# A change to a kernel

A Trainium2 kernel in Tile. Each change is traced through the code before it is run; then its result is given, and at the end why.

## The inputs

From the reference program:

~~~python
D_MODEL = 1024
BATCH = 1
SEQ = 256
DEPTH = 2
PLE_DIM = 256
D_FF = 2816
NORM_EPS = 1e-6
NEG_INF = -1e30
NUM_BUCKETS = 32
MAX_DISTANCE = 128
A_HEADS = 4
A_HEAD_DIM = 64
A_QBLOCK = 128
B_HEADS = 8
B_GROUPS = 2
B_REP = B_HEADS // B_GROUPS
B_HEAD_DIM = 64
B_CMP_LEN = 32
B_CMP_STRIDE = 16
B_CMP_HIDDEN = 256
B_SEL_BLOCK = 64
B_SEL_TOPK = 16
B_WINDOW = 512
B_QBLOCK = 64
B_SEL_FORCE = 1e6
C_HEADS = 8
C_GROUPS = 2
C_REP = C_HEADS // C_GROUPS
C_HEAD_DIM = 64
C_WINDOW = 128
C_QBLOCK = 128
A_WIDTH = A_HEADS * 2 * A_HEAD_DIM
B_WIDTH = B_HEADS * B_HEAD_DIM
B_KV = B_GROUPS * B_HEAD_DIM
C_WIDTH = C_HEADS * C_HEAD_DIM
C_KV = C_GROUPS * C_HEAD_DIM
N_BIAS_HEADS = A_HEADS + B_HEADS + C_HEADS
IN_SPLITS = (A_WIDTH, A_WIDTH, A_WIDTH,
             B_WIDTH, B_KV, B_KV, B_KV, B_KV, B_KV, B_KV, 3 * B_HEADS,
             C_WIDTH, C_KV, C_KV,
             D_MODEL, D_MODEL, D_MODEL)
kernel_name = "hybrid_diff_nsa_swa_macaron_trunk"
def setup_inputs(seed: int = 0) -> dict:
    key = jax.random.key(seed)
    ks = jax.random.split(key, 20)
    def nrm(k, shape, scale):
        return jax.random.normal(k, shape, jnp.float32) * scale
    return {
        'x': nrm(ks[0], (BATCH, SEQ, D_MODEL), 1.0),
        'p': nrm(ks[1], (DEPTH, BATCH, SEQ, PLE_DIM), 1.0),
        'norm_g': 1.0 + nrm(ks[2], (DEPTH, 4, D_MODEL), 0.05),
        'ffn1_wi': nrm(ks[3], (DEPTH, D_MODEL, 2 * D_FF), D_MODEL ** -0.5),
        'ffn1_wo': nrm(ks[4], (DEPTH, D_FF, D_MODEL), D_FF ** -0.5),
        'w_in': nrm(ks[5], (DEPTH, D_MODEL, D_IN), D_MODEL ** -0.5),
        'diff_lambda': nrm(ks[6], (DEPTH, 4, A_HEAD_DIM), 0.1),
        'diff_subln': 1.0 + nrm(ks[7], (DEPTH, 2 * A_HEAD_DIM), 0.05),
        'nsa_cmp_pos': nrm(ks[8], (DEPTH, 2, B_CMP_LEN, B_HEAD_DIM), 0.1),
        'nsa_cmp_w1': nrm(ks[9], (DEPTH, 2, B_CMP_LEN * B_HEAD_DIM, B_CMP_HIDDEN), (B_CMP_LEN * B_HEAD_DIM) ** -0.5),
        'nsa_cmp_w2': nrm(ks[10], (DEPTH, 2, B_CMP_HIDDEN, B_HEAD_DIM), B_CMP_HIDDEN ** -0.5),
        'swa_sinks': nrm(ks[11], (DEPTH, C_HEADS), 0.5),
        'w_branch': nrm(ks[12], (DEPTH, 3, A_WIDTH, D_MODEL), A_WIDTH ** -0.5),
        'w_out': nrm(ks[13], (DEPTH, D_MODEL, D_MODEL), D_MODEL ** -0.5),
        'ffn2_wi': nrm(ks[14], (DEPTH, D_MODEL, 2 * D_FF), D_MODEL ** -0.5),
        'ffn2_wo': nrm(ks[15], (DEPTH, D_FF, D_MODEL), D_FF ** -0.5),
        'w_ple': nrm(ks[16], (DEPTH, PLE_DIM, D_MODEL), PLE_DIM ** -0.5),
        'w_ple_gate': nrm(ks[17], (DEPTH, D_MODEL, D_MODEL), D_MODEL ** -0.5),
        'rel_bias': nrm(ks[18], (NUM_BUCKETS, N_BIAS_HEADS), 0.5),
        'final_norm': 1.0 + nrm(ks[19], (D_MODEL,), 0.05),
    }
def setup_inputs(seed=0):
    import zlib
    import numpy as np
    out = dict(_drawn_inputs(seed))
    spreads = {}
    factors = {'nsa_cmp_pos': 3.125, 'swa_sinks': 6.608}
    for name, (base, spread) in spreads.items():
        noise = np.random.default_rng([zlib.crc32(name.encode()), seed]).standard_normal(out[name].shape)
        drawn = base * np.exp(spread * noise) if base else spread * noise
        out[name] = jnp.asarray(drawn.astype(out[name].dtype))
    for name, factor in factors.items():
        out[name] = (out[name] * factor).astype(out[name].dtype)
    return out
~~~

## The kernel

This version passes the check below. Parts that the changes do not touch are left out, as marked.

~~~python
import math
from contextlib import ExitStack
import numpy as np
import concourse.bass as bass
import concourse.tile as tile
from concourse import mybir
from concourse._compat import with_exitstack
F32 = mybir.dt.float32
F32R = mybir.dt.float32r
U16 = mybir.dt.uint16
AF = mybir.ActivationFunctionType
ALU = mybir.AluOpType
AX = mybir.AxisListType
D, SEQ, DEPTH = 1024, 256, 2
PLE, DFF = 256, 2816
EPS = 1e-6
NEG = -1e30
NT = SEQ // 128
NK = D // 128
NF = DFF // 128
FG = DFF // 256
BUCKETS, MAXDIST = 32, 128
NB = 20
REV = 384
SUB = 1024
SKEW = 8
AHEAD = 2
RAWS = 4
# ... lines 29 to 35 stand in the diff
LEFT = 2
APART = ((0, 1), ())
WAIT = 8
# ... lines 39 to 45 stand in the diff
    c = [12 + 4 * g + 2 * pr + par for g in range(2) for par in range(2) for pr in range(2)]
    return a + b + c
def _in_columns():
    sizes = [512, 512, 512, 512, 128, 128, 128, 128, 128, 128, 24, 512, 128, 128, 1024, 1024, 1024]
    names = "aq ak av bq bkc bvc bks bvs bkw bvw bg cq ck cv ga gb gc".split()
    at, pos = {}, 0
    for n, s in zip(names, sizes):
        at[n] = np.arange(pos, pos + s)
        pos += s
    gates = at["bg"].reshape(2, 2, 2, 3).transpose(3, 0, 2, 1).reshape(-1)
    cols = {
        "A0": np.concatenate([at["aq"][:256], at["ak"][:256]]),
        "A1": np.concatenate([at["aq"][256:], at["ak"][256:]]),
        "A2": at["av"],
        "Bk": np.concatenate([at["bkc"], at["bvc"], at["bks"], at["bkw"]]),
        "Bv": np.concatenate([at["bvs"], at["bvw"], gates]),
        "Bq": at["bq"],
        "Ck": np.concatenate([at["ck"], at["cv"]]),
        "Cq": at["cq"],
    }
    for b in "abc":
# ... lines 67 to 72 left out
def _stream(i, x):
# ... lines 74 to 85 left out
    def branch(b):
        for c in range(2):
            n = f"g{'abc'[b]}{c}"
            yield n, _subs(win[:, cols[n]], 2)
            yield f"br{b}{c}", _subs(x["w_branch"][i, b][:, 512 * c:512 * c + 512], 2)
    yield from ffn("f", x["ffn1_wi"][i], x["ffn1_wo"][i])
    for n in ("A0", "A1", "A2", "Ck", "Cq", "Bk", "Bq"):
        yield n, _subs(win[:, cols[n]], SUB // len(cols[n]))
    yield "w1", np.concatenate([_subs(x["nsa_cmp_w1"][i, kv], 4) for kv in range(2)], 0)
    yield from branch(0)
    yield from branch(2)
    yield from branch(1)
    for c in range(2):
        yield f"wo{c}", _subs(x["w_out"][i][:, 512 * c:512 * c + 512], 2)
    yield from ffn("F", x["ffn2_wi"][i], x["ffn2_wo"][i])
# ... lines 101 to 104 left out
def _layout(x):
    cols = _in_columns()
    xt = x["x"].reshape(NT, 128, NK, 128).transpose(0, 3, 2, 1).reshape(NT, 128, D)
# ... lines 108 to 113 left out
    return {
        "x": x["x"].reshape(SEQ, D),
        "xt": xt,
        "wbv": np.stack([x["w_in"][i][:, cols["Bv"]].reshape(NK, 128, 280).transpose(1, 0, 2).reshape(128, -1)
# ... lines 118 to 121 left out
        "ngt": g.reshape(-1, NK, 128).transpose(2, 0, 1).reshape(128, -1),
# ... lines 123 to 154 left out
class Flow:
    def __init__(self):
        self.lanes = {}
    def start(self, side, pace, lane=0):
        self.lanes.setdefault(lane, [[], 0.0])[0].append((side, pace))
        return side
    def step(self, lane):
        if next(lane[0][0][0], self) is self:
            lane[0].pop(0)
    def tick(self, work=1.0):
        for lane in self.lanes.values():
            if lane[0]:
                lane[1] += lane[0][0][1] * work
                while lane[1] >= 1.0 and lane[0]:
                    lane[1] -= 1.0
                    self.step(lane)
    def join(self, side, ready=lambda: False):
        while not ready() and any(s is side for lane in self.lanes.values() for s, _ in lane[0]):
            for lane in self.lanes.values():
                if lane[0]:
                    self.step(lane)
@with_exitstack
def trunk(ctx: ExitStack, tc: tile.TileContext, a: dict, out: bass.AP, index: list):
    nc = tc.nc
    PS = bass.MemoryType.PSUM
    flow = Flow()
    base = ctx.enter_context(tc.tile_pool(name="base", bufs=1))
# ... lines 182 to 195 left out
    def blk(name):
        return base.tile([128, 2, NK, 128], F32R, tag="blk", bufs=6, name=name)
# ... lines 198 to 201 left out
    def split(hi, lo, src, scale=None):
        if scale is None:
            nc.scalar.activation(hi, src, AF.Copy)
            sub(lo, src, hi.bitcast(F32))
        else:
            nc.scalar.activation(hi, src, AF.Copy, scale=scale)
            nc.vector.scalar_tensor_tensor(lo, src, scale, hi.bitcast(F32), op0=ALU.mult, op1=ALU.subtract)
# ... lines 209 to 218 left out
    class Weights:
        def __init__(self, width, pieces, per, push=True, apart=()):
            self.width, self.per, self.pieces, self.apart = width, per, pieces, apart
            self.tiles, self.at = [None] * len(pieces), [None] * len(pieces)
            if push:
                for j in range(len(pieces)):
                    self.push(j)
        def push(self, j):
            self.at[j] = len(queue)
            queue.append(lambda: self.tiles.__setitem__(j, load(*self.pieces[j], 2 if self.at[j] < 2 else 1, j in self.apart)))
        def __call__(self, k):
            j = k // self.per
            fetch(self.at[j] + AHEAD + 1)
            hi, lo = self.tiles[j]
            s = slice((k % self.per) * self.width, (k % self.per + 1) * self.width)
            return hi[:, s], lo[:, s]
# ... lines 235 to 239 left out
    class Seven:
# ... lines 241 to 247 left out
        def begin(self):
            f, first = self.src["12"]
            p, y = where[self.i, f][0] + first, self.y()
# ... lines 251 to 256 left out
        def fill(self, n):
            f, first = self.src[n]
            self.raw[n] = []
            for j in range(self.count):
                raw = base.tile([128, SUB], F32, tag="raw", bufs=RAWS, name="raw")
                nc.sync.dma_start(raw, a["wst"][where[self.i, f][0] + first + j])
# ... lines 263 to 268 left out
        def make(self, n):
# ... lines 270 to 272 left out
            elif n not in self.raw:
                self.fill(n)
            self.tiles[n] = []
            for raw in self.raw[n]:
                hi = base.tile([128, SUB], F32R, tag="wh", bufs=WBUFS, name="wh")
                lo = base.tile([128, SUB], F32R, tag="wl", bufs=WBUFS, name="wl")
                split(hi, lo, raw)
# ... lines 280 to 287 left out
    def load(src, n, parts=1, apart=False):
        raw = base.tile([128, SUB], F32, tag="raw", bufs=RAWS, name="raw")
        if apart:
            both = base.tile([128, 2, SUB], F32R, tag="blk", bufs=6, name="wb")
            hi, lo = both[:, 0], both[:, 1]
# ... lines 293 to 295 left out
        for p in range(parts):
            s = slice(p * n // parts, (p + 1) * n // parts)
            nc.sync.dma_start(raw[:, s], src[:, s])
            split(hi[:, s], lo[:, s], raw[:, s])
            if between:
                between.pop()()
        return hi, lo
    where, pos = {}, 0
    for i, n, c in index:
        where[i, n] = (pos, c)
        pos += c
    def streamed(i, name, width, push=True, apart=()):
        p, c = where[i, name]
        return Weights(width, [(a["wst"][p + j], SUB) for j in range(c)], SUB // width, push, apart)
    def last_product(lhs, nk, done, name, w):
        def run():
            for t, s in ((0, slice(0, 512)), (1, slice(0, 256)), (1, slice(256, 512))):
                ps = mm_bank(f"{name}{t}")[:, s]
                for k in range(nk):
                    wh, wl = w(k)
                    xh, xl = lhs(t, k)
# ... lines 317 to 323 stand in the diff
                for t, k in ((0, step), (1, step - skew)):
                    if 0 <= k < nk:
                        wh, wl = w(k)
                        if k == 0:
                            ps[t] = product_bank(f"{name}{t}")
                        xh, xl = lhs(t, k)
                        mul3(ps[t][:, :w.width], xh, xl, wh, wl, k == 0, k == nk - 1)
# ... lines 331 to 337 stand in the diff
            self.row = row
            self.stat = [stats[:, row, t, :] for t in range(NT)]
            self.T = [None] * NT
            self.kept = None
        def keep(self):
            self.kept = base.tile([128, NT, NK, 128], F32, tag="blk", bufs=6, name="xg")
        def turned(self, t, k, src, pin=False):
            if self.T[t] is None:
                self.T[t] = blk("nT")
            T, n = self.T[t], src.shape[-1] // 128
            g = ngt[:, self.row, k:k + n]
            if self.row % 2 == 0 and self.row < 4 * DEPTH:
                if self.kept is None:
                    self.keep()
                scaled = self.kept[:, t, k:k + n, :]
            else:
                scaled = stage("scaled")[:, :128 * n].rearrange("p (m q) -> p m q", q=128)
            ins = [nc.vector.tensor_tensor(scaled, src.rearrange("p (m q) -> p m q", q=128), g[:, :, None].to_broadcast([128, n, 128]), op=ALU.mult),
                   nc.scalar.activation(T[:, 0, k:k + n, :], scaled, AF.Copy)]
            if pin:
                for x in ins:
                    tc.keep_in_program_order(x)
            sub(T[:, 1, k:k + n, :], scaled, T[:, 0, k:k + n, :].bitcast(F32))
        def turn_late(self, t):
            collect = turn_by_dma(current[0], h[:, t, :512], 4)
            def side():
# ... lines 364 to 368 left out
            flow.start(side(), 1.0, ("nt", t))
# ... lines 370 to 389 left out
        def lhs(self, t, k):
            return self.T[t][:, 0, k, :], self.T[t][:, 1, k, :]
    def residual(norm, c, scale, final=False):
        s = slice(512 * c, 512 * c + 512)
        def done(t, ps):
# ... lines 395 to 397 left out
            elif c == 0 and norm.row % 2:
                norm.turn_late(t)
            else:
                norm.turn(t, c)
            norm.square(t, c)
            if c == 1:
                norm.finish(t)
        return done
    def residual_last(norm, scale):
        def done(t, x, s):
            o = slice(512 + s.start, 512 + s.stop)
            st = norm.stat[t]
# ... lines 410 to 420 left out
            else:
                norm.finish(t)
            finished(t, s.start, norm.r(t))
        return done
    last = []
    def finish(t, start, stop):
        if not last:
            last.append(base.tile([128, SUB], F32, tag="raw", bufs=RAWS, name="gfin"))
            nc.sync.dma_start(last[0], rows(a["gfin"], [[1, D]]))
            last.append(base.tile([128, NT, D], F32, tag="blk", bufs=6, name="hg"))
        gfin, hg = last
        nc.vector.tensor_tensor(hg[:, t, start:stop], h[:, t, start:stop], gfin[:, start:stop], op=ALU.mult)
    def finished(t, extra, r):
        gfin, hg = last
# ... lines 435 to 444 left out
    def turn_by_dma(pool, src, m):
# ... lines 446 to 450 left out
        def collect(late, whole=None):
            whole = stage("whole") if whole is None else whole
# ... lines 453 to 456 left out
    def ffn(i, n, norm, after, aside=None):
# ... lines 458 to 466 left out
        def collect(t, upto=0):
            for entry in [e for e in pending[t] if e[1] <= upto or e[0] <= now[0]]:
                pending[t].remove(entry)
                _, first, m, whole = entry
                kept = None
                if first == SPLIT:
# ... lines 473 to 475 left out
                split(gT[t][:, 0, first:first + m, :], gT[t][:, 1, first:first + m, :], whole(now[0] > len(ahead) - 6, kept))
        def opened_by(f, t, x):
            held[f // 2, t] = pool.tile([128, 512], F32, tag="gated", bufs=5, name="gated")
            m = 256 if f == FG - 1 else 512
            nc.scalar.activation(held[f // 2, t][:, :m], x[:, :m], AF.Silu, scale=norm.r(t))
# ... lines 481 to 484 left out
        def gated(f, t, x):
            if f % 2 == 0:
                opened_by(f, t, x)
            if f % 2 or f == FG - 1:
                closed(f, t, x)
# ... lines 490 to 492 left out
        def combine():
            xs = norm.kept
            both = [blk("xs") for _ in range(2)]
            made = {}
            def one(n, x, y, op):
                made[n] = stage("sum").rearrange("p (m q) -> p m q", q=128)
                nc.vector.tensor_tensor(made[n], x, y, op=op)
                z = both[(n - 1) // 2]
                k = slice(4 * ((n - 1) % 2), 4 * ((n - 1) % 2) + 4)
                split(z[:, 0, k], z[:, 1, k], made[n])
# ... lines 503 to 517 left out
        def plain(f, w):
            ps = [None] * NT
            for j in range(4):
                for t in range(NT):
                    if j == 0:
                        ps[t] = product_bank(f"ff{t}")
                    for k in (2 * j, 2 * j + 1):
                        mul3(ps[t], *norm.lhs(t, k), *w(k), k == 0, k == NK - 1)
                    if j == 3:
                        with tc.high_priority(offset=150):
                            gated(f, t, ps[t])
                yield
        def seven(fa, fb, w):
            def times(ps, lhs, name, start):
                for k, (wh, wl) in enumerate(w(name)):
                    mul3(ps, *lhs(k), wh, wl, start and k == 0, k == 3, skip_group_check=True)
# ... lines 534 to 539 left out
            times(p1, lambda k: norm.lhs(0, k), "11", True)
# ... lines 541 to 552 left out
            with tc.high_priority(offset=150):
                gated(fb, 0, plus("c12", u, p2))
# ... lines 555 to 557 left out
            with tc.high_priority(offset=150):
                gated(fb, 1, plus("c22", u, p7))
            yield
            times(p1, lambda k: norm.lhs(0, 4 + k), "21", False)
            with tc.high_priority(offset=150):
                gated(fa, 0, p1)
            yield
            times(p7, lambda k: norm.lhs(1, 4 + k), "t4", False)
            with tc.high_priority(offset=150):
                gated(fa, 1, plus("c21", v, p7))
# ... lines 568 to 577 left out
        def lines():
# ... lines 579 to 592 left out
            first = groups[1][0][1]
            groups[1] = iter(groups[1])
            at, line, w = [0, 0], [None] * 2, [None] * 2
            for j, kind in enumerate(kinds):
                if j == (6 if aside else 2):
                    queue.append(first.begin)
                if at[kind] == 0:
                    if kind:
                        g, w[1] = next(groups[1])
                        line[1] = seven(g[1], g[0], w[1])
                    else:
                        g = next(groups[0])
                        w[0] = streamed(i, f"{n}{g}", 512, False)
                        line[0] = plain(g, w[0])
                w[kind].push(order[at[1]] if kind else at[0])
                at[kind] = (at[kind] + 1) % (7 if kind else 4)
                yield line[kind]
        def outer():
            inner = [k for k in range(NF) if not SPLIT <= k < SPLIT + 4]
            plain = [streamed(i, f"{n}o{c}", 512, False) for c in range(2)]
# ... lines 613 to 624 left out
            for c in range(2):
                for step in range(len(inner) + SKEW):
                    if step < len(inner) and inner[step] % 2 == 0:
                        plain[c].push(inner[step] // 2)
                    if step in beside[c]:
                        if c:
                            plain[c].push(SPLIT // 2 + 1)
                        else:
                            parted.push(beside[c][step])
            ps = [[None] * NT for _ in range(2)]
            part, s2 = {}, {}
            def token_sums():
# ... lines 637 to 639 left out
                def one(m, x, y, op):
# ... lines 641 to 643 left out
                    split(z[:, 0, k], z[:, 1, k], made[m])
# ... lines 645 to 649 left out
            def times(o, lhs, ws, start, stop):
                for k, (wh, wl) in enumerate(ws):
                    mul3(o, *lhs(k), wh, wl, start and k == 0, stop and k == 1, skip_group_check=True)
# ... lines 653 to 655 left out
            norm_half = norm.half
            def extra(name):
                if name == "11":
                    part["p1"] = y_bank("p1")
                    times(part["p1"], lambda k: gathered(0, SPLIT + k), parted("11"), True, True)
                    part["v"] = pool.tile([128, 512], F32, tag="v", bufs=1, name="v")
                    nc.scalar.activation(part["v"], part["p1"], AF.Copy)
                    add(0, 0, part["p1"])
                elif name == "t1":
                    part["p5"] = tp_bank("p5")
                    times(part["p5"], s2[1], parted("t1"), True, True)
                elif name == "t2":
                    p6, v = tp_bank("p6"), part["v"]
                    times(p6, s2[2], parted("t2"), True, True)
                    nc.vector.tensor_tensor(v, v, p6, op=ALU.add)
                    part["u"] = pool.tile([128, 512], F32, tag="gated", bufs=5, name="u")
                    nc.vector.tensor_tensor(part["u"], v, part["p5"], op=ALU.add)
                    add(0, 1, part["u"])
                elif name == "t3":
                    p7, u, v = tp_bank("p7"), part["u"], part["v"]
# ... lines 676 to 680 left out
                elif name == "21":
                    times(ps[0][0], lambda k: gathered(0, SPLIT + 2 + k), parted("21"), False, False)
                elif name == "t4":
                    times(ps[0][1], lambda k: gathered(1, SPLIT + 2 + k), parted("t4"), False, False)
                elif name == "22":
                    times(ps[1][0], s2[4], [plain[1](SPLIT + 2 + k) for k in range(2)], False, False)
            def run(c):
                done = after(c)
                def go():
                    for step in range(len(inner) + SKEW):
                        if c == 0 and step == 2:
# ... lines 692 to 694 left out
                        for t, x in ((0, step), (1, step - SKEW)):
                            if 0 <= x < len(inner):
# ... lines 697 to 699 left out
                                if x == len(inner) - 1:
                                    with tc.high_priority(offset=150):
                                        done(t, ps[c][t])
                                flow.tick()
                        if step in beside[c]:
                            extra(beside[c][step])
                return go
            return [run(c) for c in range(2)]
        def beside():
            if not steps:
                steps.append(aside(pool))
            next(steps[0])
        steps, ahead = [], list(lines())
        def products():
            make = combine()
            for at, line in enumerate(ahead):
# ... lines 716 to 719 left out
                if at < 4:
                    next(make)
                next(line)
# ... lines 723 to 731 left out
    def attention(i, norm, after):
# ... lines 733 to 743 left out
        def toT(dst, t, blocks, srcs):
# ... lines 745 to 748 left out
            split(dst[:, 0, blocks, ts], dst[:, 1, blocks, ts], v)
        turning = []
        def late_T(name, dst, t, n, sb):
            if name not in TURNS:
                return toT(dst, t, slice(0, n), [sb[:, 128 * k:128 * k + 128] for k in range(n)])
            collect = turn_by_dma(pool, sb, n)
            def side():
# ... lines 756 to 758 left out
                split(dst[:, 0, :n, ts], dst[:, 1, :n, ts], collect(name in ON_DVE))
                yield
            turning.append(flow.start(side(), 1.0, ("qt", name, t)))
        def turned_all():
            while turning:
                flow.join(turning.pop(0))
# ... lines 765 to 788 left out
        def softmax(p, ps, bias, sink=None):
            n = len(ps)
            st = pool.tile([128, 32], F32, tag="st", bufs=4, name="st")
            for j in range(n):
                low = 3.0e38 if sink is None else sink[:, j:j + 1]
# ... lines 794 to 799 left out
        def turned(blocks):
# ... lines 801 to 804 left out
            split(T[:, 0, :n], T[:, 1, :n], ps[:, :n * 128].rearrange("p (j q) -> p j q", q=128))
            return T
        def pipelined(units, first, second):
            last = None
            for u in list(units) + [None]:
                if u is not None:
                    state = yield from first(u)
                if last is not None:
                    yield from second(*last)
                last = None if u is None else (u, state)
        def band(first):
            b = pool.tile([128, 4, 256], F32, tag="band", bufs=2, name="band")
            read_band(b, first)
# ... lines 818 to 820 left out
        qk, va, yA = [None] * 2, [None], [None] * NT
        def done_a(m):
            def done(t, ps):
# ... lines 824 to 826 left out
                nc.scalar.activation(sb[:, :256], ps[:, :256], AF.Copy, scale=norm.eighth(t))
                nc.vector.tensor_scalar(sb[:, 256:], ps[:, 256:], norm.r(t), None, op0=ALU.mult)
                late_T(f"A{m}", qk[m], t, 4, sb)
            return done
        def done_av(t, ps):
            if t == 0:
                va[0] = blk("va").rearrange("p x (t k) e -> p x t (k e)", t=2)
            split(va[0][:, 0, t], va[0][:, 1, t], ps, norm.r(t))
        def attend_a():
            bnd = band(0)
            def first(u):
                m, t = u
                nk = 128 * (t + 1)
                s = scores("s", qk[m], [0, 1], t, lambda x, r, k: qk[m][r, x, 2 + k, :nk])
# ... lines 841 to 843 left out
                for st in softmax([p[:, j, :nk] for j in range(4)], [s[j // 2][:, j % 2, :nk] for j in range(4)],
                                  [back(bnd[:, 2 * m + j % 2], nk) for j in range(4)]):
# ... lines 846 to 848 left out
                for x in range(2):
                    nc.vector.tensor_scalar(p[:, 2 + x, :nk], p[:, 2 + x, :nk], st[:, 10 + x:11 + x], None, op0=ALU.mult)
                    nc.vector.scalar_tensor_tensor(p[:, x, :nk], p[:, x, :nk], st[:, 8 + x:9 + x], p[:, 2 + x, :nk],
# ... lines 852 to 854 left out
            def second(u, p):
# ... lines 856 to 874 left out
                if m == 0:
                    yA[t] = y_tile("yA")
                ps = tp_bank("yt")
                transposes(ps, [y[:, x * 128:x * 128 + 128] for x in range(2)])
                split(yA[t][:, 0, 2 * m:2 * m + 2], yA[t][:, 1, 2 * m:2 * m + 2],
                      ps[:, :256].rearrange("p (k q) -> p k q", k=2), sg[:, i:i + 1])
                yield
            yield from pipelined([(m, t) for m in range(2) for t in range(NT)], first, second)
        kB, qB, vB, half, sig = [None], [None], [None], [None], [None] * NT
        def done_bk(t, ps):
# ... lines 885 to 887 left out
            for c in range(2):
# ... lines 889 to 891 left out
                nc.scalar.activation(dst[:, :, 0, :], src, AF.Copy, scale=norm.r(t))
# ... lines 893 to 901 left out
                else:
                    late_T("Bk", kB[0], t, 4, sb)
        def values(v, ps, scale):
            o = v.rearrange("p g (x d) -> p g x d", x=2)
            split(o[:, :, 0], o[:, :, 1], ps.rearrange("p (g d) -> p g d", d=64), scale)
        def done_bv(t, ps):
            if t == 0:
                vB[0] = pool.tile([128, 2, NT, 2, 128], F32R, name="vB")
            for s in range(2):
                values(vB[0][:, s, t], ps[:, 128 * s:128 * s + 128], norm.r(t))
            sig[t] = pool.tile([128, 24], F32, name=f"sig{t}")
            nc.scalar.activation(sig[t], ps[:, 256:280], AF.Tanh, scale=norm.half(t))
            nc.vector.tensor_scalar(sig[t], sig[t], 0.5, 0.5, op0=ALU.mult, op1=ALU.add)
        def done_q(dst, name):
            def done(t, ps):
                if t == 0:
                    dst[0] = heads(name)
                sb = stage()
                nc.scalar.activation(sb, ps, AF.Copy, scale=norm.eighth(t))
                ps = tp_bank("qt")
                transposes(ps, [sb[:, 128 * k:128 * k + 128] for k in range(4)])
                v, ts = ps.rearrange("p (k q) -> p k q", q=128), slice(t * 128, (t + 1) * 128)
                rows = [slice(0, 64), slice(64, 128)]
                for par in range(2):
                    nc.scalar.activation(dst[0][rows[par], par, :, ts], v[rows[par]], AF.Copy)
                for par in range(2):
                    sub(dst[0][rows[1 - par], par, :, ts], v[rows[par]], dst[0][rows[par], par, :, ts].bitcast(F32))
            return done
        w1 = w2 = None
        def second_weights():
# ... lines 932 to 935 left out
            split(w2[:, 0], w2[:, 1], raw[:, :384])
        kc, vc, c_sb = [None], [None], [None]
        es = [None]
        def tokens():
            pos = pool.tile([128, 2, 2, 8], F32, name="pos")
            nc.sync.dma_start(pos, a["pos"][i].rearrange("p (v s j) -> p v s j", v=2, s=2))
            e = pool.tile([128, 2, 2, 8, 32], F32, tag="p", bufs=3, name="e")
            nc.vector.memset(e[:, :, 1, :, 31:32], 0.0)
            for kv in range(2):
                for s in range(2):
                    nc.vector.tensor_tensor(
                        e[:, kv, s, :, 0:32 - s],
                        half[0][:, 2 * kv:2 * kv + 2, :].rearrange("p g (n j) -> p j (g n)", j=8)[:, :, s:],
                        pos[:, kv, s, :, None].to_broadcast([128, 8, 32 - s]), op=ALU.add)
            es[0] = base.tile([128, 2, 2, 8, 2, 32], F32R, tag="blk", bufs=6, name="es")
            ev = es[0].rearrange("p a b c x n -> p (a b c) x n")
            split(ev[:, :, 0], ev[:, :, 1], e.rearrange("p a b c n -> p (a b c) n"))
        def compress():
            c_ps = mm_bank("cmp")
            for kv in range(2):
                for k in range(16):
                    both = es[0][:, kv, k // 8, k % 8].rearrange("p x n -> p (x n)")
                    wh, wl = w1(16 * kv + k)
# ... lines 959 to 965 stand in the diff
            yield
            g_ps = tp_bank("gl")[:, :128]
            for k in range(4):
                nc.tensor.matmul(g_ps[:, 32 * k:32 * k + 32], c_sb[0][:64, 128 * k:128 * k + 128], fold, start=True, stop=True)
            yield
            gl = pool.tile([128, 128], F32, name="gl")
            nc.scalar.activation(gl, g_ps, AF.Square)
            nc.vector.tensor_scalar(gl, gl, 0.044715, 1.0, op0=ALU.mult, op1=ALU.add)
            nc.vector.tensor_tensor(gl, gl, g_ps, op=ALU.mult)
            yield
            nc.scalar.activation(gl, gl, AF.Tanh, scale=math.sqrt(2.0 / math.pi))
            nc.vector.tensor_scalar(gl, gl, 0.5, 0.5, op0=ALU.mult, op1=ALU.add)
            nc.vector.tensor_tensor(gl, gl, g_ps, op=ALU.mult)
            yield
            hid = pool.tile([128, 2, 128], F32R, name="hid")
            split(hid[:, 0], hid[:, 1], gl)
            yield
            yield
            w2h, w2l = w2[:, 0], w2[:, 1]
            k_ps = tp_bank("kc")
            for f in range(2):
                s, n = slice(128 * f, 128 * f + 128), slice(32 * f, 32 * f + 32)
                mul3(k_ps[:, :32], w2h[:, s], w2l[:, s], hid[:, 0, n], hid[:, 1, n], f == 0, f == 1)
            kt = pool.tile([128, 2, 2, 16], F32R, name="kc")
            split(kt[:, :, 0], kt[:, :, 1], k_ps[:, :32].rearrange("p (g n) -> p g n", g=2))
            yield
            v_ps = tp_bank("vc")
            rows_ = base.tile([128, 2, 2, 128], F32R, tag="stage", bufs=4, name="rows")
            for f in range(2):
                for x in range(2):
                    nc.vector.tensor_copy(
                        rows_[:, x, f].rearrange("p (g h n) -> p g h n", g=2, h=4),
                        hid[:, x, 64 + 32 * f:96 + 32 * f].rearrange("p (g n) -> p g n", g=2)[:, :, None, :].to_broadcast([128, 2, 4, 16]))
            yield
            for f in range(2):
                s = slice(256 + 64 * f, 320 + 64 * f)
                mul3(v_ps[:, :64], rows_[:, 0, f], rows_[:, 1, f], w2h[:, s], w2l[:, s], f == 0, f == 1)
            yield
            vc[0] = pool.tile([128, 1, 128], F32R, name="vc")
            values(vc[0], v_ps[:, :64], None)
            kc[0] = kt
            yield
            for t in range(NT):
                yield from attend_cmp(t)
# ... lines 1010 to 1012 left out
        def gather(y, y_ps, g):
# ... lines 1014 to 1020 left out
            split(y[:, 0, 2 * g:2 * g + 2, :], y[:, 1, 2 * g:2 * g + 2, :], v)
        yB, pcT, readyB = [None] * NT, {}, [0] * NT
        def attend_cmp(t):
            s_ps = tp_bank("sc")
            for j in range(4):
                for par in range(2):
                    o = slice(64 * j + 32 * par, 64 * j + 32 * par + 32)
                    nc.tensor.matmul(s_ps[:, o], qB[0][:, par, j, t * 128:(t + 1) * 128],
# ... lines 1029 to 1052 left out
        def own(t, g):
# ... lines 1054 to 1057 left out
            split(T[:, 0], T[:, 1], o)
            return T
        def attend_b():
            bnd, y_ps = {}, {}
            def first(u):
# ... lines 1063 to 1065 left out
                if t == 0:
                    p = pool.tile([128, 4, 2, 128], F32, tag="p", bufs=3, name="p")
                    s = stacked("s", qB[0], [2 * g, 2 * g + 1], 0, lambda x, r, m: kB[0][r, x, g:g + 3:2, :128])
# ... lines 1069 to 1071 left out
                    br = [back(bnd[g][:, j], 128) for j, k in rows]
                else:
                    p = pool.tile([128, 4, 256], F32, tag="p", bufs=3, name="p")
                    s = stacked("s", qB[0], [2 * g, 2 * g + 1], 1, lambda x, r, m: kB[0][r, x, 2 * ss[0] + g, :])
                    pr = [p[:, j] for j in range(4)]
                    sr = [s[j // 2][:, j % 2] for j in range(4)]
                    br = [back(bnd[g][:, j], 256) for j in range(4)]
# ... lines 1079 to 1081 left out
                for st in softmax(pr, sr, br):
# ... lines 1083 to 1095 left out
            def second(u, p):
                g, t, ss = u
                if yB[t] is None:
# ... lines 1099 to 1118 left out
            yield from pipelined([(g, t, ss) for t, sets in ((0, [(0, 1)]), (1, [(0,), (1,)])) for g in range(2) for ss in sets], first, second)
        kC, qC, vC, yC = [None], [None], [None], [None] * NT
        def done_ck(t, ps):
# ... lines 1122 to 1127 left out
            nc.scalar.activation(dst[:, :, 0, :], src, AF.Copy, scale=norm.r(t))
            nc.vector.tensor_copy(dst[:, :, 1, :], dst[:, :, 0, :])
            late_T("Ck", kC[0], t, 2, sb)
            values(vC[0][:, t], ps[:, 128:256], norm.r(t))
        def attend_c():
            bnd = {}
            for t in range(NT):
                yC[t] = y_tile("yC")
            def first(u):
                g, t = u
                nk = 128 * (t + 1)
                if g not in bnd:
                    bnd[g] = band(12 + 4 * g)
                s = stacked("s", qC[0], [2 * g, 2 * g + 1], t, lambda x, r, m: kC[0][r, x, g, :nk])
                yield
                p = pool.tile([128, 4, 256], F32, tag="p", bufs=3, name="p")
                sink = nsink[:, i, 4 * g:4 * g + 4]
                pr = [p[:, j, :nk] for j in range(4)]
                st = None
                for st in softmax(pr, [s[j // 2][:, j % 2, :nk] for j in range(4)], [back(bnd[g][:, j], nk) for j in range(4)], sink):
                    yield
                sub(st[:, 8:12], st[:, 0:4], sink)
                nc.scalar.activation(st[:, 8:12], st[:, 8:12], AF.Exp)
                nc.vector.tensor_tensor(st[:, 8:12], st[:, 8:12], st[:, 4:8], op=ALU.add)
                nc.vector.reciprocal(st[:, 12:16], st[:, 8:12])
                for j in range(4):
                    nc.scalar.activation(pr[j], pr[j], AF.Copy, scale=st[:, 12 + j:13 + j])
                yield
                return p
            def second(u, p):
                g, t = u
                y_ps = y_bank("yc")
                T = [turned([p[:, j, 128 * k:128 * k + 128] for j in range(4)]) for k in range(t + 1)]
                for _ in T:
                    yield
                for k in range(t + 1):
                    weighted(y_ps, vC[0][:, k, g], T[k].rearrange("p x j q -> p x (j q)"), k == 0, k == t)
                    yield
                gather(yC[t], y_ps, g)
                yield
            yield from pipelined([(g, t) for g in range(2) for t in range(NT)], first, second)
        def branch(b, yT, side, last=False):
            def parts(c):
                th = [None] * NT
                s = slice(512 * c, 512 * c + 512)
                def gate(t, ps):
                    th[t] = pool.tile([128, 512], F32, tag="th", bufs=4, name="th")
                    nc.scalar.activation(th[t], ps, AF.Tanh, scale=norm.half(t))
                def mix(t, ps):
                    if b == 0:
                        nc.vector.scalar_tensor_tensor(merged[t][:, s], th[t], 1.0, ps, op0=ALU.add, op1=ALU.mult)
                    else:
                        nc.vector.scalar_tensor_tensor(th[t], th[t], 1.0, ps, op0=ALU.add, op1=ALU.mult)
                        nc.vector.tensor_tensor(merged[t][:, s], merged[t][:, s], th[t], op=ALU.add)
                    if last:
                        if c == 0:
                            mT[t] = blk("mT")
                        ps = tp_bank("mt")
                        transposes(ps, [merged[t][:, 512 * c + 128 * k:512 * c + 128 * k + 128] for k in range(4)])
                        split(mT[t][:, 0, 4 * c:4 * c + 4, :], mT[t][:, 1, 4 * c:4 * c + 4, :],
                              ps.rearrange("p (k q) -> p k q", k=4), 0.5)
                return gate, mix
# ... lines 1190 to 1198 stand in the diff
                def gates(t, ks):
                    for k in ks:
                        if k == 0:
                            gate_ps[t] = product_bank(f"gate{t}")
                        mul3(gate_ps[t], *norm.lhs(t, k), *wg(k), k == 0, k == NK - 1)
                        flow.tick()
                    if ks[-1] == NK - 1:
                        with tc.high_priority(offset=150):
                            both[1][0](t, gate_ps[t])
                yield lambda: gates(0, range(NK))
                yield lambda: gates(1, range(NK - LEFT))
                ws = [streamed(i, f"br{b}{c}", 512) for c in range(2)]
                def tile(t):
                    for c in range(2):
                        ps = bank("mm" if t == 0 or c else "s", 2, f"br{t}")
                        for k in range(4):
                            wh, wl = ws[c](k)
                            mul3(ps, yT[t][:, 0, k, :], yT[t][:, 1, k, :], wh, wl, k == 0, k == 3)
                            flow.tick()
                        with tc.high_priority(offset=150):
                            both[c][1](t, ps)
                yield lambda: flow.join(sides[side], lambda: readyB[0] == 2)
                yield lambda: tile(0)
# ... lines 1222 to 1237 stand in the diff
        yield project("A2", done_av)
# ... lines 1239 to 1271 stand in the diff
        ws = [streamed(i, f"wo{c}", 512, apart=APART[c]) for c in range(2)]
        def out():
            ps = {}
            for c, t, ks in ((0, 0, range(NK)), (1, 0, range(2)), (0, 1, range(NK)), (1, 0, range(2, NK)), (1, 1, range(NK))):
                for k in ks:
                    if k == 0:
                        ps[c, t] = product_bank(f"wo{t}")
                    mul3(ps[c, t], mT[t][:, 0, k, :], mT[t][:, 1, k, :], *ws[c](k), k == 0, k == NK - 1)
                    flow.tick()
                if ks[-1] == NK - 1:
                    with tc.high_priority(offset=150):
                        done[c](t, ps[c, t])
        yield out
    def ple(i, norm, after):
        pT = pp = None
        def begin():
            nonlocal pT, pp
            raw = base.tile([128, SUB], F32, tag="raw", bufs=RAWS, name="praw")
            nc.sync.dma_start(raw[:, :2 * SEQ], a["pT"][i])
            pT = base.tile([128, 2, 2, SEQ], F32R, tag="blk", bufs=6, name="pT")
            split(pT[:, 0], pT[:, 1], raw[:, :2 * SEQ].rearrange("p (k q) -> p k q", k=2))
# ... lines 1293 to 1295 left out
        def gate(s, add):
            def done(t, ps, o=slice(0, 512)):
                th = stage("th")[:, o]
                p = slice(s.start + o.start, s.start + o.stop)
                nc.scalar.activation(th, ps, AF.Tanh, scale=norm.half(t))
# ... lines 1301 to 1305 left out
            return done
        last_layer = i == DEPTH - 1
        yield begin
        for c in range(2):
            yield product(lambda t, k: (pT[:, 0, k, t * 128:(t + 1) * 128], pT[:, 1, k, t * 128:(t + 1) * 128]), 2,
                          plain(slice(512 * c, 512 * c + 512)), "pp", streamed(i, f"pp{c}", 512), 2)
        for c in range(2):
            make = last_product if c and last_layer else product
            yield make(norm.lhs, NK, gate(slice(512 * c, 512 * c + 512), after(c)), "pg", streamed(i, f"pg{c}", 512))
    ngt = base.tile([128, 4 * DEPTH + 1, NK], F32, name="ngt")
# ... lines 1316 to 1331 left out
    def rows(src, steps):
        return bass.AP(tensor=src.tensor, offset=src.offset, ap=[[0, 128]] + steps)
    def read_band(b, first, queue=nc.sync):
        ap = table[:, :]
        queue.dma_start(b, bass.AP(tensor=ap.tensor, offset=ap.offset + first * REV, ap=[[1, 128], [REV, 4], [1, 256]]))
    def back(b, n, step=1):
        return bass.AP(tensor=b.tensor, offset=b.offset + step * (n - 1), ap=list(b.ap)[:-1] + [[-step, n]])
# ... lines 1339 to 1396 left out
    nc.scalar.dma_start(ngt, a["ngt"].rearrange("p (n k) -> p n k", k=NK))
# ... lines 1398 to 1429 left out
    for step in work:
        step()
    while opened:
        opened.pop().close()
def kernel(**inputs):
    import concourse.bacc as bacc
    from concourse.bass_utils import run_bass_kernel_spmd
# ... lines 1437 to 1443 left out
    for n, v in host.items():
        arrays[f"in_{n}"] = v
        aps[n] = nc.dram_tensor(f"in_{n}", v.shape, mybir.dt.from_np(v.dtype), kind="ExternalInput").ap()
    y = nc.dram_tensor("out_y", (SEQ, D), F32, kind="ExternalOutput").ap()
# ... lines 1448 to 1451 left out
~~~

## The check

Each version is built for the chip and then run in the instruction-level simulator with its race detector on. The run must end, and the outputs must be finite and agree with the reference within bounds. A version can fail by a data race, a semaphore race, a deadlock, NaN or inf, wrong values, a read of memory that it has not written, or a refusal by the build. The simulator fills memory that was never written with NaN and refuses most reads of bytes that still belong to an earlier tile. Tile gives a tile its slot at its first write; tiles of one tag take their slots in the order in which the code first writes them, while other ready work may be reordered; a deadlock over slots is found when the kernel is built.

## Change 1, to the kernel above

~~~diff
--- before.py
+++ after.py
@@ -29,7 +29,9 @@
 WBUFS = 6
 FIRST, LAST = 7, 3
 SPLIT = 16
-TURNS = ('A0','A1')
+ROOM = {'A0': 1, 'A1': 1, 'A2': 1, 'Ck': 0.5, 'Cq': 1.0, 'Bk': 1.0, 'Bv': 0.547, 'Bq': 1.5, 'cmp': 0.35, 'br0': 1.0, 'br2': 1.0}
+ORDER = 'Ck Cq C! Bv Bk Bq ga0 ma0 ga1 e B! cmp ma1 gc0 mc0 gc1 mc1'
+TURNS = ('A0', 'A1')
 ON_DVE = TURNS
 QWAIT = 8
 SHARE = 2
@@ -39,7 +41,7 @@
 LATE_ON = False
 FLIPS = ["flip"]
 POINTS = (5, 8, 11, 14, 18, 21)
-PACE_A, PACE_B, PACE_C = 0.75, 0.72, 0.6
+PACE_A, PACE_B, PACE_C = 0.931, 0.76, 0.69
 def _head_order():
     a = [0, 1, 2, 3]
     b = [4 + 4 * g + 2 * pr + par for g in range(2) for par in range(2) for pr in range(2)]
@@ -317,7 +319,7 @@
                     mul3(ps, xh, xl, wh[:, s], wl[:, s], k == 0, k == nk - 1)
                 done(t, ps, s)
         return run
-    def product(lhs, nk, done, name, w, skew=SKEW):
+    def product(lhs, nk, done, name, w, skew=SKEW, room=1.0):
         def run():
             ps = [None] * NT
             for step in range(nk + skew):
@@ -331,7 +333,7 @@
                         if k == nk - 1:
                             with tc.high_priority(offset=150):
                                 done(t, ps[t])
-                        flow.tick(w.width / 512)
+                        flow.tick(room)
         return run
     class Norm:
         def __init__(self, row):
@@ -959,7 +961,7 @@
                     o = c_ps[:64, kv * 256:(kv + 1) * 256]
                     nc.tensor.matmul(o, both, wh, start=k == 0, stop=False)
                     nc.tensor.matmul(o, both, wl, start=False, stop=k == 15)
-                    flow.tick(0.35)
+                    flow.tick(ROOM['cmp'])
             c_sb[0] = stage("c_sb")
             nc.vector.tensor_copy(c_sb[0][:64], c_ps[:64])
         def compressed():
@@ -1190,9 +1192,9 @@
             def gated(c, done):
                 return product(norm.lhs, NK, done, "gate", streamed(i, f"g{'abc'[b]}{c}", 512))
             def mixed(c, done):
-                return product(lambda t, k: (yT[t][:, 0, k, :], yT[t][:, 1, k, :]), 4, done, "br", streamed(i, f"br{b}{c}", 512), 4)
+                return product(lambda t, k: (yT[t][:, 0, k, :], yT[t][:, 1, k, :]), 4, done, "br", streamed(i, f"br{b}{c}", 512), 4, ROOM[f"br{b}"])
             both = [parts(c) for c in range(2)]
-            if last:
+            def closing():
                 yield gated(0, both[0][0])
                 wg = streamed(i, f"g{'abc'[b]}1", 512)
                 gate_ps = [None] * NT
@@ -1222,16 +1224,15 @@
                 yield lambda: flow.join(sides[side])
                 yield lambda: gates(1, range(NK - LEFT, NK))
                 yield lambda: tile(1)
-            else:
-                for c in range(2):
-                    yield gated(c, both[c][0])
-                yield
-                yield lambda: flow.join(sides[side])
-                for c in range(2):
-                    yield mixed(c, both[c][1])
+            def piece(kind, c):
+                if kind == "g":
+                    return gated(c, both[c][0])
+                step = mixed(c, both[c][1])
+                return lambda: (flow.join(sides[side]), step())
+            return closing() if last else piece
         mT = [None] * NT
         def project(name, done, width=512):
-            return product(norm.lhs, NK, done, name, streamed(i, name, width))
+            return product(norm.lhs, NK, done, name, streamed(i, name, width), room=ROOM[name])
         yield begin
         yield project("A0", done_a(0))
         yield project("A1", done_a(1))
@@ -1239,33 +1240,35 @@
         sides = {}
         def start(name, side, pace, lane=0):
             sides[name] = flow.start(side, pace, lane)
-        def until(steps):
-            for x in steps:
-                if x is None:
-                    return
-                yield x
+        wbv = a["wbv"][i]
+        parts_of = {"a": branch(0, yA, "a"), "c": branch(2, yC, "c")}
         yield turned_all
         yield lambda: start("a", attend_a(), PACE_A)
-        first = branch(0, yA, "a")
-        yield from until(first)
-        yield project("Ck", done_ck, 256)
-        yield project("Cq", done_q(qC, "qC"))
-        yield lambda: start("c", attend_c(), PACE_C)
-        yield from first
-        yield project("Bk", done_bk)
-        yield second_weights
-        yield tokens
-        wbv = a["wbv"][i]
-        yield product(norm.lhs, NK, done_bv, "Bv",
-                      Weights(280, [(wbv[:, k * 280:(k + n) * 280], n * 280) for k, n in ((0, 3), (3, 3), (6, 2))], 3))
-        yield project("Bq", done_q(qB, "qB"))
-        yield lambda: start("b", attend_b(), PACE_B)
-        w1 = streamed(i, "w1", 256)
-        yield compress
-        yield lambda: start("compressed", compressed(), 1.0, 1)
-        second = branch(2, yC, "c")
-        yield from until(second)
-        yield from second
+        for x in ORDER.split():
+            if x[0] in "gm" and x[1] in "ac":
+                yield parts_of[x[1]](x[0], int(x[2]))
+            elif x == "Ck":
+                yield project("Ck", done_ck, 256)
+            elif x == "Cq":
+                yield project("Cq", done_q(qC, "qC"))
+            elif x == "C!":
+                yield lambda: start("c", attend_c(), PACE_C)
+            elif x == "Bk":
+                yield project("Bk", done_bk)
+            elif x == "e":
+                yield second_weights
+                yield tokens
+            elif x == "Bv":
+                yield product(norm.lhs, NK, done_bv, "Bv",
+                              Weights(280, [(wbv[:, k * 280:(k + n) * 280], n * 280) for k, n in ((0, 3), (3, 3), (6, 2))], 3), room=ROOM["Bv"])
+            elif x == "Bq":
+                yield project("Bq", done_q(qB, "qB"))
+            elif x == "B!":
+                yield lambda: start("b", attend_b(), PACE_B)
+            elif x == "cmp":
+                w1 = streamed(i, "w1", 256)
+                yield compress
+                yield lambda: start("compressed", compressed(), 1.0, 1)
         yield from branch(1, yB, "b", True)
         yield lambda: wide.__setitem__(slice(0, 2), [True, -1])
         done = [after(c) for c in range(2)]
~~~

### Trace

1. Hunks in order.
 - Constants: adds `ROOM` and `ORDER`; `TURNS` changes only in spacing.
 - Paces: A 0.75 to 0.931, B 0.72 to 0.76, C 0.6 to 0.69.
 - `product`: adds `room=1.0`, and the tick becomes `flow.tick(room)`.
 - `compress`: the tick reads `ROOM['cmp']`, still 0.35.
 - `branch`: stops being a generator and returns `closing()` or `piece`. Touches tag `th`, `merged` and the weight queue.
 - Tail of `attention`: steps follow `ORDER`. Touches the order of `qC`, `vB`, `kB`, `qB`, `es`, the `p` and `blk` tags, PSUM banks and the flow lanes. No semaphore is written by hand.

2. Names and keys. `project` reads `ROOM[name]` for A0, A1, A2, Ck, Cq, Bk, Bq; all are keys. Bv passes `room=ROOM["Bv"]`. `mixed` reads `ROOM[f"br{b}"]`, and only b = 0 and 2 reach `mixed`, since branch 1 goes through `closing()`. `product(..., 4, ROOM[...])` fills `skew` and `room` in order. The other callers (`gated`, `ple`) have width 512, so the default 1.0 equals the old `w.width / 512`. Ck has width 256, and 0.5 equals the old value. Bv: 280/512 = 0.547. Bq goes from 1.0 to 1.5. Closed by those numbers.

3. Is `branch` still usable without being a generator? `both = [parts(c) for c in range(2)]` now runs when `parts_of` is built. `parts` makes only `th = [None] * NT`, a slice and two functions, so no tile is allocated early. `closing` contains the yields and sees `both`, `ws` and `tile` by closure. `yield from branch(1, yB, "b", True)` receives a generator. `parts_of` is built after `mT`, `yA`, `yC` and `sides` exist. In `piece`, `step` is local to each call, so the lambda for `ma0` cannot pick up the product of `ma1`. Closes.

4. Is the weight stream consumed in the order it is pushed? `mixed` calls `streamed` when `piece("m", c)` is evaluated, just before that step is yielded; `gated` and `project` do likewise. Pushes therefore run Ck, Cq, Bv, Bk, Bq, ga0, br00, ga1, w1, br01, gc0, br20, gc1, br21, and uses run the same way. The DRAM position comes from `where[i, name]`, not from stream order, so the host order in `_stream` need not match. `w1` is assigned before `yield compress`. Closes.

5. Data order among the parts.
 - `merged[t][:, s]` is written by b = 0 and accumulated by b = 2. ma0 and ma1 stand before mc0 and mc1, so each 512-column half is written before it is added to.
 - `th`: ga0 takes two, ma0 reads them, ga1 takes two, ma1 reads them. The gates alone need at most four slots of `bufs=4`, even if ga1 is scheduled early.
 - `tokens` reads `half[0]`, made by `done_bk`; Bk precedes `e`. `compress` reads `es[0]` and `w1`; `e` precedes `cmp`. `attend_b` starts after Bv, Bk and Bq, so `vB`, `sig`, `kB`, `qB` exist. `attend_c` starts after Ck and Cq.
 - ma0 and ma1 join `sides["a"]` first, mc0 and mc1 join `sides["c"]`; both are started earlier. Joining a finished side returns at once, because `any(s is side ...)` is false.
All close.

6. Flow by hand. Side a starts after A2. Work up to the end of Bk: Ck 16 x 0.5 = 8, Cq 16, Bv 8.75, Bk 16, in all 48.75; times 0.931 gives about 45 steps. The old order gave gates 32 + Ck 8 + Cq 16 = 56, times 0.75 = 42 steps, before the join. So a has about as many steps behind it when Bk ends as it had at the old join. Bq then adds 24 and ga0 16 before ma0 joins. Lane 0 holds a, c, b in that order and `step` takes only the head, so c cannot run before a ends.

7. Does moving Bk and Bq ahead of a's join overfill tag `blk`, with 6 slots of 2 x 8 x 128 x 4 = 8192 bytes? Known holders are two `nT`, `va`, and later `es` and `mT`. `qk` may be another, and `heads(name)` has the same 8192 bytes, but the lines that allocate `qk`, `kB` and `heads` are left out. If all were in `blk`, at kB the live set would be nT 2, `qk` 2, `va`, `qC`, `kB` = 7, and kB would wait for a slot of attend_a. That wait alone is no cycle: a's remaining instructions do not need kB and may be scheduled ahead. Here a cycle could come from a shared second resource, such as the transpose bank held by Bk, taken before a's remaining `tp_bank("yt")`. By step 6 a is largely through by then. The printed lines do not show this failure; it stays a risk.

8. `es` is in `blk` for certain. It is first written in `e`, after ma0 has joined a, so `va` has no later reader; the old order had the same join before `tokens`. Tile `e` takes tag `p`, 3 slots: even if c still ran, `pipelined` keeps at most the current and previous unit, 2 plus `e` = 3. `e` is released by the split into `es`, which does not depend on c's progress. Closes.

9. Can b outrun the compressed side? Old c work before `cmp`: mixed 16 + Bk 16 + Bv 8.75 + Bq 16 = 56.75, times 0.6 = 34 steps, then 32 x 0.35 = 11.2 of work in `cmp`. New, if a ends near Bk's end: Bq 24 + ga0 16 + ma0 8 + ga1 16 = 64, times 0.69 = 44, so c may finish at or before `cmp` and b may take up to about 8 steps before lane 1 starts. Those first steps are `first(u)` for t = 0, which needs `qB`, `kB`, `sig` and the band, but nothing from the compressed side. `second` and `own` are partly left out, so how they meet `pcT` and `readyB` cannot be read. After `cmp` the new order gives 8 + 16 + 8 + 16 + 8 = 56 work against 48, so compressed has more ticks before the last join. No fault is shown.

10. PSUM and race questions. The Trainium skill's PSUM page warns that two engines in one bank and quadrant collide and that a second `first_mm` clears an open group's bits. The change adds no manual bank sharing: `product` still asks for `product_bank`, and order between engines comes from tile dependencies. `c_ps` in `compress` is unchanged, its two kv groups running one after the other. No SBUF pool grows and no tile shape changes, so no space sum is needed.

11. Weighing. No certain fault appears: names, keys, pushes and first writes all close. The riskiest new access is the kB and qB writes while side a may still hold its tiles (a deadlock, if any), followed by b's earlier start against `compressed`. The dependencies that are visible are kept by `flow.join(sides[side])` inside `piece` and by Bk standing before `e`. The forecast is a pass, with deadlock as the leading alternative.

Verdict before the run: it passes the check (chance of passing: 70 in 100).

### Result

The version passed the check. It also gave the right result on a Trainium2 chip.

## Why change 1 passed

A near version read memory that it had not written, or went out of bounds:

~~~text
RuntimeError: Attempt to read data for sbuf tensor merged0_1687 (id: 331) accessed memory that's potentially conflicting with
  - gT0_163 (line 468, id: 34)
~~~

From that version to this one:

~~~diff
--- before.py
+++ after.py
@@ -30,7 +30,7 @@
 FIRST, LAST = 7, 3
 SPLIT = 16
-ROOM = {"A0": 1, "A1": 1, "A2": 1, "Ck": 0.1, "Cq": 0.5, "Bk": 0.1, "Bv": 0.35, "Bq": 0.5, "cmp": 0.1, "br0": 0.5, "br2": 0.15}
-ORDER = "a a Ck Cq a a C! Bk e Bv Bq c B! cmp c c c"
-TURNS = ('A0','A1')
+ROOM = {'A0': 1, 'A1': 1, 'A2': 1, 'Ck': 0.5, 'Cq': 1.0, 'Bk': 1.0, 'Bv': 0.547, 'Bq': 1.5, 'cmp': 0.35, 'br0': 1.0, 'br2': 1.0}
+ORDER = 'Ck Cq C! Bv Bk Bq ga0 ma0 ga1 e B! cmp ma1 gc0 mc0 gc1 mc1'
+TURNS = ('A0', 'A1')
 ON_DVE = TURNS
 QWAIT = 8
@@ -42,5 +42,5 @@
 FLIPS = ["flip"]
 POINTS = (5, 8, 11, 14, 18, 21)
-PACE_A, PACE_B, PACE_C = 1.2,1.2,1.0
+PACE_A, PACE_B, PACE_C = 0.931, 0.76, 0.69
 def _head_order():
     a = [0, 1, 2, 3]
@@ -1195,5 +1195,5 @@
                 return product(lambda t, k: (yT[t][:, 0, k, :], yT[t][:, 1, k, :]), 4, done, "br", streamed(i, f"br{b}{c}", 512), 4, ROOM[f"br{b}"])
             both = [parts(c) for c in range(2)]
-            if last:
+            def closing():
                 yield gated(0, both[0][0])
                 wg = streamed(i, f"g{'abc'[b]}1", 512)
@@ -1225,9 +1225,10 @@
                 yield lambda: gates(1, range(NK - LEFT, NK))
                 yield lambda: tile(1)
-            else:
-                for part, c in ((gated, 0), (gated, 1), (mixed, 0), (mixed, 1)):
-                    if part is mixed and c == 0:
-                        yield lambda: flow.join(sides[side])
-                    yield part(c, both[c][part is mixed])
+            def piece(kind, c):
+                if kind == "g":
+                    return gated(c, both[c][0])
+                step = mixed(c, both[c][1])
+                return lambda: (flow.join(sides[side]), step())
+            return closing() if last else piece
         mT = [None] * NT
         def project(name, done, width=512):
@@ -1241,10 +1242,10 @@
             sides[name] = flow.start(side, pace, lane)
         wbv = a["wbv"][i]
-        a_, c_ = branch(0, yA, "a"), branch(2, yC, "c")
+        parts_of = {"a": branch(0, yA, "a"), "c": branch(2, yC, "c")}
         yield turned_all
         yield lambda: start("a", attend_a(), PACE_A)
         for x in ORDER.split():
-            if x in ("a", "c"):
-                yield next({"a": a_, "c": c_}[x])
+            if x[0] in "gm" and x[1] in "ac":
+                yield parts_of[x[1]](x[0], int(x[2]))
             elif x == "Ck":
                 yield project("Ck", done_ck, 256)
~~~

The easiest break is the coverage of `merged`. Only b = 0 overwrites a half: `scalar_tensor_tensor(merged[t][:, s], th[t], 1.0, ps, ...)`. Branches 2 and 1 read it first: `tensor_tensor(merged[t][:, s], merged[t][:, s], th[t], op=ALU.add)`. So both halves need b = 0's mix before any other. In `ORDER`, `ma0` and `ma1` each stand once and ahead of `mc0`, `mc1` and branch 1. `parts_of[x[1]](x[0], int(x[2]))` names the half, and the join is folded in: `lambda: (flow.join(sides[side]), step())`.

The near version's `branch` yields five items: two `gated`, the join as its own item, two `mixed`. Its `ORDER` holds four `a` and four `c`, each one `next(...)`. The fourth draw is `mixed` with c = 0, so `mixed` with c = 1 is never drawn for a or for c. Columns 512 to 1023 of `merged` stay unwritten. The first reader is likely branch 1's `mix` for c = 1, adding to bytes that still belong to `gT0`, as the message says of `merged0`. The rule is write before read: the count comes from the code, the refusal from the message.

The trace in hindsight. The forecast was right. Step 5 decided it: "each 512-column half is written before it is added to". It names only b = 2 as the adder; branch 1 adds too, after both, so the closing still holds. Step 3 has one false phrase: "`closing` sees `both`, `ws` and `tile` by closure"; `ws` and `tile` are made inside `closing`, and only `both` comes from outside. The counts recompute: 48.75 and about 45, 56 and 42, 56.75 and 34, 64 and 44, 56 against 48. Step 7 rested on left-out allocations of `qk`, `kB` and `heads`; step 9 on the guess that a ends near Bk's end and on partly left-out `second` and `own`. The pass settles step 7's slot deadlock and step 9's early b for this order; it says nothing of other orders.

To carry over. When a change draws a generator's steps by a hand-written order list, count every yield, joins included, against the draws. Check that the overwriting step covers each slice before any accumulating step reads it.
